# A change to a kernel

A Trainium2 kernel in raw Bass. Each change is traced through the code before it is run; then its result is given, and at the end why.

## The inputs

From the reference program:

~~~python
D_MODEL = 1024
BATCH = 1
SEQ = 2048
DEPTH = 2
DEC_BATCH = 8
DEC_SEQ = 16
PAST_LEN = 128
CHUNK = 64
N_PAST_CHUNKS = 8
PAST_BAND = N_PAST_CHUNKS * CHUNK
BAND = (N_PAST_CHUNKS + 1) * CHUNK
MIX_WIDTH = 3 * D_MODEL // 4
X_WIDTH = D_MODEL // 4
D_INNER = MIX_WIDTH + X_WIDTH
HD_A = 64
H_A = MIX_WIDTH // HD_A
REL_CLIP = 128
DK_B = 128
DV_B = 128
H_B = MIX_WIDTH // DK_B
H_X = 4
HD_X = X_WIDTH // H_X
N_MEM = 256
N_MIXERS = 2
N_A = (DEPTH + 1) // 2
N_B = DEPTH // 2
D_PROJ = 3 * MIX_WIDTH + X_WIDTH + D_INNER
EPS = 1e-6
NEG = -1e30
F32 = jnp.float32
kernel_name = 'hybrid_streaming_encoder_step'
_drawn_inputs = setup_inputs
def setup_inputs(seed: int = 0) -> dict:
    key = jax.random.key(seed)
    ks = jax.random.split(key, 18)
    band_len = min(PAST_BAND, PAST_LEN)
    def nrm(k, shape, s=1.0):
        return s * jax.random.normal(k, shape, F32)
    return {
        'x_prompt': nrm(ks[0], (BATCH, SEQ, D_MODEL)),
        'x_sample': nrm(ks[1], (DEC_BATCH, DEC_SEQ, D_MODEL)),
        'cache_a_k': nrm(ks[2], (N_A, DEC_BATCH, band_len, H_A, HD_A)),
        'cache_a_v': nrm(ks[3], (N_A, DEC_BATCH, band_len, H_A, HD_A)),
        'state_b': nrm(ks[4], (N_B, DEC_BATCH, H_B, DK_B, DV_B), 0.3),
        'cache_mem_k': nrm(ks[5], (DEPTH, DEC_BATCH, N_MEM, H_X, HD_X)),
        'cache_mem_v': nrm(ks[6], (DEPTH, DEC_BATCH, N_MEM, H_X, HD_X)),
        'mem_prompt': nrm(ks[7], (BATCH, N_MEM, D_MODEL)),
        'ln_g': 1.0 + nrm(ks[8], (DEPTH, D_MODEL), 0.02),
        'w_in': nrm(ks[9], (DEPTH, D_MODEL, D_PROJ), D_MODEL ** -0.5),
        'w_out': nrm(ks[10], (DEPTH, D_INNER, D_MODEL), D_INNER ** -0.5),
        'rel_bias_table': nrm(ks[11], (N_A, H_A, 2 * REL_CLIP + 1), 0.5),
        'lower_bounds': nrm(ks[12], (N_B, MIX_WIDTH)),
        'hgrn_norm_g': 1.0 + nrm(ks[13], (N_B, MIX_WIDTH), 0.02),
        'mem_norm_g': 1.0 + nrm(ks[14], (DEPTH, D_MODEL), 0.02),
        'w_mem_kv': nrm(ks[15], (DEPTH, D_MODEL, 2 * X_WIDTH), D_MODEL ** -0.5),
        'final_g': 1.0 + nrm(ks[16], (D_MODEL,), 0.02),
    }
def setup_inputs(seed=0):
    import zlib
    import numpy as np
    out = dict(_drawn_inputs(seed))
    spreads = {}
    factors = {'hgrn_norm_g': 6.024, 'mem_norm_g': 2.773, 'final_g': 2.858}
    for name, (base, spread) in spreads.items():
        noise = np.random.default_rng([zlib.crc32(name.encode()), seed]).standard_normal(out[name].shape)
        drawn = base * np.exp(spread * noise) if base else spread * noise
        out[name] = __import__('jax').numpy.asarray(drawn.astype(out[name].dtype))
    for name, factor in factors.items():
        out[name] = (out[name] * factor).astype(out[name].dtype)
    return out
~~~

## The kernel

This version passes the check below. Parts that the changes do not touch are left out, as marked.

~~~python
from contextlib import ExitStack
import concourse.bass as bass
from concourse import mybir
F32 = mybir.dt.float32
F32R = mybir.dt.float32r
U32 = mybir.dt.uint32
ALU = mybir.AluOpType
ACT = mybir.ActivationFunctionType
AX_X = mybir.AxisListType.X
P = 128
D = 1024
KD = D // P
SEQ = 2048
NT = SEQ // P
# ... lines 15 to 17 left out
MIX = 768
MG = MIX // P
HA, HD = 12, 64
HX = 4
NMEM = 256
XW = HX * HD
# ... lines 24 to 36 left out
def counted(eng, value):
    return value if isinstance(value, int) else eng.to_reg(value)
# ... lines 39 to 131 left out
def setup(nc, sem, sb_in, ps_in, v):
# ... lines 133 to 139 left out
    s_sq, s_ms, s_rs, s_xn, s_tp, s_ev, s_wg, s_kv, s_kvev, s_kt, s_ktev, s_lbx, s_lbe = (
        sem(f"su_{n}") for n in ("sq", "ms", "rs", "xn", "tp", "ev", "wg", "kv", "kvev", "kt", "ktev", "lbx", "lbe"))
    with ExitStack() as ctx:
# ... lines 143 to 153 left out
        kv = sb("kv", [P, 4, 2 * XW])
# ... lines 155 to 160 left out
        with nc.Block() as block:
            @block.sync
            def _(sp):
# ... lines 164 to 168 left out
                for i in range(4):
# ... lines 170 to 172 left out
                    for out, cols in ((mem_k_prompt, slice(0, XW)), (mem_v_prompt, slice(XW, 2 * XW))):
                        sp.dma_start(out[l, 0, rows].rearrange("p h d -> p (h d)"), kv[:, i, cols]).then_inc(s_out, 16)
# ... lines 175 to 177 left out
            def _(act):
# ... lines 179 to 186 left out
                for t in range(2):
                    nc.scalar.activation(sq[:], xm[:, t], ACT.Square, accum_out=ss[:, t:t + 1]).then_inc(s_sq, 1)
# ... lines 189 to 197 left out
                for i in range(4):
                    l, t = divmod(i, 2)
                    act.wait_ge(s_kv, i + 1)
                    nc.scalar.copy(kv[:, i], KV[i][:]).then_inc(s_kvev, 1)
# ... lines 202 to 222 left out
            def _(dve):
                link = Chain(dve, c_dve)
                dve.wait_ge(s_sq, 2)
                nc.vector.tensor_scalar(ms[:], ss[:], 1.0 / D, EPS, ALU.mult, ALU.add).then_inc(s_ms, 1)
                dve.wait_ge(s_rs, 1)
                for t in range(2):
                    nc.vector.tensor_scalar(xn[:, t], xm[:, t], rs[:, t:t + 1], None, ALU.mult).then_inc(s_xn, 1)
                dve.wait_ge(s_gm, 32)
                for l in range(2):
                    dve.wait_ge(s_wkv[l], 16)
                    for half in range(2):
                        ks = slice(4 * half, 4 * half + 4)
                        nc.vector.tensor_tensor(wkv[:, l, ks], wkv[:, l, ks],
                                                g_mem[:, l, ks].unsqueeze(2).to_broadcast([P, 4, 2 * XW]),
                                                ALU.mult).then_inc(s_wg, 1)
# ... lines 238 to 241 left out
                nc.vector.tensor_scalar(extv[:, 511:511 + 2 * CLIP], back, -1.0, None, ALU.mult).then_inc(s_extv, 1)
# ... lines 243 to 249 left out
                for i in range(4):
                    l, t = divmod(i, 2)
                    dve.wait_ge(s_kvev, i + 1)
                    nc.vector.tensor_copy(mem_v[:, l, t], kv[:, i, XW:2 * XW]).then_inc(c_dve, 1)
# ... lines 254 to 277 left out
def norm_transpose(nc, l, sem, sb_in, ps_in, x_of, ident, neg_half, xh, xl, ahead):
    s_in = [sem(f"nt{l}_in{i}") for i in range(4)]
    s_sq, s_ms, s_rs, s_xn, s_tp, s_hi, s_lo = (sem(f"nt{l}_{n}") for n in ("sq", "ms", "rs", "xn", "tp", "hi", "lo"))
    with ExitStack() as ctx:
        sb, ps = sb_in(ctx), ps_in(ctx)
        xt = [sb(f"nt{l}_x{i}", [P, D]) for i in range(4)]
# ... lines 284 to 289 left out
        def tiles(eng, body):
            sweep(eng, 0, NT - 4, 4, body)
            for t in range(NT - 4, NT + 1):
                body(t, t % 4)
        def exists(t):
            return not isinstance(t, int) or t <= TS
        with nc.Block() as block:
            @block.sync
            def _(sp):
                def body(t, p):
                    wait(sp, s_xn, t - 3)
                    sp.dma_start(xt[p][:], x_of(t)).then_inc(s_in[p], 16)
# ... lines 302 to 304 left out
            def _(act):
                def square(t, p):
# ... lines 307 to 309 left out
                    nc.scalar.activation(sq[:], xt[p][:], ACT.Square, accum_out=ss[:, p:p + 1]).then_inc(s_sq, 1)
# ... lines 311 to 328 left out
            def _(dve):
                def mean(t, p):
                    dve.wait_ge(s_sq, t + 1)
                    wait(dve, s_rs, t - 3)
                    nc.vector.tensor_scalar(ms[:, p:p + 1], ss[:, p:p + 1], 1.0 / D, EPS, ALU.mult, ALU.add).then_inc(s_ms, 1)
                def scale(t, p):
                    dve.wait_ge(s_rs, t + 1)
                    wait(dve, s_tp, t * 2 - 2)
                    nc.vector.tensor_scalar(xn[p % 2][:], xt[p][:], rs[:, p:p + 1], None, ALU.mult).then_inc(s_xn, 1)
# ... lines 338 to 363 left out
def project(nc, l, sem, sb_in, ps_in, xh, xl, w_pairs, first, g_ln, lb, lb1, proj, kgate):
# ... lines 365 to 375 left out
    with ExitStack() as ctx:
# ... lines 377 to 384 left out
        with nc.Block() as block:
# ... lines 386 to 406 left out
            def _(act):
# ... lines 408 to 412 left out
                for lo, hi, kind, scale in parts:
                    def body(c, p):
                        if not (isinstance(c, int) and c == NG - 1):
                            high(c + 1, 1 - p)
                        for b, (at, n) in enumerate(BLOCKS):
                            act.wait_ge(s_mm, c * NBLK + (b + 1))
                            wait(act, s_st[b], c * 16)
                            if kind == plain:
                                nc.scalar.mul(stage[b][:], acc[b][:, 0:n], scale).then_inc(s_stage, 1)
# ... lines 422 to 435 left out
            def _(dve):
                def low(c, p):
                    wait(dve, s_w, (c - p) * 8)
                    wait(dve, s_wl, c)
                    nc.vector.tensor_tensor(wg[:], wraw[:, :, p * P:(p + 1) * P],
                                            g_ln[:, l].unsqueeze(2).to_broadcast([P, KD, P]), ALU.mult).then_inc(s_wg, 1)
# ... lines 442 to 446 left out
                for lo, hi, kind, _ in parts:
                    def body(c, p):
# ... lines 449 to 452 left out
                        for b, (at, n) in enumerate(BLOCKS):
                            dve.wait_ge(s_sig, (c - lo + seen) * NBLK + (b + 1))
                            if kind == gate:
                                nc.vector.tensor_tensor(stage[b][:], acc[b][:, 0:n], stage[b][:], ALU.mult).then_inc(s_stage, 1)
                            else:
                                g = bass.ds(c - GK, 1)
                                nc.vector.tensor_scalar(stage2[b][:], stage2[b][:], lb1[:, g], None, ALU.mult)
                                nc.vector.tensor_scalar(stage[b][:], stage[b][:], lb1[:, g], lb[:, g],
                                                        ALU.mult, ALU.add).then_inc(s_stage, 1)
# ... lines 462 to 529 left out
    def __init__(self, col, tiles, split, score, bias, pv, heads=(0,), at=None):
        self.col, self.tiles, self.split, self.score, self.bias, self.pv = col, tiles, split, score, bias, pv
# ... lines 532 to 538 left out
        ins = nc.tensor.matmul(sc[rows, cols], q, k, start=True, stop=True)
# ... lines 540 to 549 left out
        ins = nc.scalar.activation(se[:, i * w:(i + 1) * w], src[:, i * w:(i + 1) * w], ACT.Exp, bias=minimum[:, i:i + 1],
                                   scale=-1.0, accum_out=total[:, h:h + 1])
# ... lines 552 to 555 left out
        ins = nc.tensor.transpose(tp[:, at:at + P], se[:, i * P:(i + 1) * P], ident[:])
# ... lines 557 to 578 left out
        ins = nc.tensor.matmul(ob[rows, col:col + HD], pt[:, i * P + cols.start:i * P + cols.stop], val,
                               start=first[sum_of(rows, i)] == n, stop=last[sum_of(rows, i)] == n)
# ... lines 581 to 592 left out
def sample_attention(nc, name, sem, sb_in, ps_in, ident, units_of, loads, o_s, bias_width, ahead, extra=None, later=None,
# ... lines 594 to 596 left out
    with ExitStack() as ctx:
# ... lines 598 to 606 left out
        OB = ps(f"{name}_OB", [P, 1024])
# ... lines 608 to 610 left out
        with nc.Block() as block:
# ... lines 612 to 624 left out
            def _(pe):
# ... lines 626 to 636 left out
                def values(u):
                    pe.wait_ge(s_eva, NR + u + 1)
                    pe.wait_ge(s_evd, NR + u + 1)
                    unit_pv(nc, units[u], pt[u % 2], OB).then_inc(s_pv, 1)
# ... lines 641 to 688 left out
            def _(act):
# ... lines 690 to 692 left out
                for n, (srcs, dst) in enumerate(turns):
                    act.wait_ge(s_tp, n + 1)
                    half = len(srcs) // 2
                    nc.scalar.copy(dst[0], (TP, OB)[n % 2][:, 0:half * P].rearrange("p (g n) -> p g n", n=P)).then_inc(s_eva, 1)
# ... lines 697 to 734 left out
def sample_band(nc, sem, sb_in, ps_in, v, o_s, ahead, later):
# ... lines 736 to 755 left out
    def extra(bufs, dve, s_bias):
# ... lines 757 to 763 left out
        for b in range(SB):
            ins = nc.vector.tensor_scalar(bias[:, :, 4 * P + b * SL:4 * P + (b + 1) * SL], tn[:], offn[:, b:b + 1], None,
                                          ALU.add)
# ... lines 767 to 775 left out
def sample_cross(nc, l, sem, sb_in, ps_in, v, o_s, ahead, side):
# ... lines 777 to 789 left out
    def units_of(bufs):
        kT, vals, q, off, bias = bufs
        flat = bias[:].rearrange("p b n -> p (b n)")
        return [halves(h, HD * (h % 2), h // 2, q, kT, None, vals, None, 8, 4, flat, MIX + h * HD) for h in range(HX)]
    def extra(bufs, dve, s_bias):
        kT, vals, q, off, bias = bufs
        link = Chain(dve, sem(f"{name}_cdve"))
        link(nc.vector.tensor_tensor(off[:], seqmask[:, 0:4], seqmask[:, 4:8], ALU.add))
        link(nc.vector.tensor_scalar(off[:], off[:], -BIG, BIG, ALU.mult, ALU.add))
        nc.vector.tensor_copy(bias[:], off[:].unsqueeze(2).to_broadcast([P, 4, 2 * P])).then_inc(s_bias, 1)
    sample_attention(nc, name, sem, sb_in, ps_in, ident, units_of, loads, o_s, 8 * P, ahead, extra, side=side)
def sample_hgrn(nc, sem, sb_in, ps_in, v, o_s, later):
    ident, proj, seqmask, neg_half = v["ident"], v["proj"], v["seqmask"], v["neg_half"]
    tok = slice(SEQ, NTOK)
    LEVELS = 5
    s_ld, s_st, s_tp, s_ev, s_lv, s_cp, s_qz, s_o, s_kz, s_kv, s_s, s_oc, s_sq, s_ms, s_rs, s_out, c_pool, c_dve = (
        sem(f"sh_{n}") for n in ("ld", "st", "tp", "ev", "lv", "cp", "qz", "o", "kz", "kv", "s", "oc", "sq", "ms", "rs",
                                 "out", "cpool", "cdve"))
    with ExitStack() as ctx:
        sb, ps = sb_in(ctx), ps_in(ctx)
        q, f, k, iT = (sb(f"sh_{n}", [P, MIX]) for n in ("q", "f", "k", "iT"))
        qm = {m: sb(f"sh_q{m}", [P, MIX]) for m in (1, 2, 4, 8, 16)}
        km = {m: sb(f"sh_k{m}", [P, MIX]) for m in (2, 4, 8, 16)}
        tm = {m: sb(f"sh_t{m}", [P, MIX // m]) for m in (2, 4, 8, 16)}
        qm[0], km[0], km[1], tm[1] = q, k, k, f
        am, inat, knat = (sb(f"sh_{n}", [P, MIX]) for n in ("a", "inat", "knat"))
# ... lines 816 to 819 left out
        sq = sb("sh_sq", [P, MIX])
        ssq, ms, rs = (sb(f"sh_{n}", [P, MG]) for n in ("ssq", "ms", "rs"))
        SC = [ps(f"sh_SC{i}", [P, 1024]) for i in range(2)]
        TP = ps("sh_TP", [P, 1024])
        OB = ps("sh_OB", [P, 1024])
        with nc.Block() as block:
# ... lines 826 to 858 left out
            def update(h, dve, link):
                dve.wait_ge(s_o, h + 1)
                link(nc.vector.tensor_tensor(st[:, :, h], st[:, :, h],
                                             tm[16][:, h * SB:(h + 1) * SB].unsqueeze(2).to_broadcast([P, SB, P]), ALU.mult))
                dve.wait_ge(s_kv, h + 1)
                for c in range(2):
                    bs = slice(4 * c, 4 * c + 4)
                    ins = nc.vector.tensor_tensor(st[:, bs, h], st[:, bs, h],
                                                  SC[h % 2][:, 512 * c:512 * c + 512].rearrange("p (b v) -> p b v", v=P), ALU.add)
                ins.then_inc(s_s, 1)
            @block.scalar
            def _(act):
                act.wait_ge(s_oc, 1)
                nc.scalar.activation(sq[:], o_s[:, 0:MIX], ACT.Square).then_inc(s_sq, 1)
            @block.vector
            def _(dve):
# ... lines 875 to 877 left out
                link(nc.vector.tensor_tensor(qm[1][:], q[:], f[:], ALU.mult))
                for m in (1, 2, 4, 8):
                    n = MIX // (2 * m)
# ... lines 881 to 885 left out
                    nc.vector.tensor_tensor(two(qm[2 * m])[:, :, 1], two(qm[m])[:, :, 1],
                                            tot[:, :, 0].to_broadcast([P, n, m]), ALU.mult)
                    nc.vector.tensor_tensor(two(km[2 * m])[:, :, 0], two(km[m])[:, :, 0],
                                            tot[:, :, 1].to_broadcast([P, n, m]), ALU.mult)
                    link(nc.vector.tensor_tensor(tm[2 * m][:].unsqueeze(2), tot[:, :, 0], tot[:, :, 1], ALU.mult))
# ... lines 891 to 893 left out
                for i in range(LEVELS):
                    dve.wait_ge(s_lv, i + 1)
                    nc.vector.copy_predicated(am[:].rearrange("p (c n) -> p c n", n=P),
                                              masks[:, i:i + 1].bitcast(U32).to_broadcast([P, MG, P]),
                                              SC[i % 2][:, 0:MIX].rearrange("p (h n) -> p h n", n=P)).then_inc(s_cp, 1)
# ... lines 899 to 904 left out
                for h in range(MG):
                    hs = slice(h * P, (h + 1) * P)
                    wait(dve, s_o, h - 1)
                    nc.vector.tensor_copy(bass.AP(qz[h % 2][:].tensor, 0, [[SB * P, P], [P + SL, SB], [1, SL]]),
                                          qm[16][:, hs].rearrange("p (b n) -> p b n", n=SL)).then_inc(s_qz, 1)
                    wait(dve, s_kv, h - 1)
                    nc.vector.tensor_tensor(kz[h % 2][:], knat[:, hs].unsqueeze(1).to_broadcast([P, SB, P]),
                                            seqmask[:].unsqueeze(2).to_broadcast([P, SB, P]), ALU.mult).then_inc(s_kz, 1)
# ... lines 913 to 915 left out
                nc.vector.tensor_copy(o_s[:, 0:512], OB[:, 0:512])
                nc.vector.tensor_copy(o_s[:, 512:MIX], OB[:, 512:MIX]).then_inc(s_oc, 1)
                dve.wait_ge(s_sq, 1)
                link(nc.vector.tensor_reduce(ssq[:], sq[:].rearrange("p (h d) -> p h d", d=P), AX_X, ALU.add))
                nc.vector.tensor_scalar(ms[:], ssq[:], 1.0 / P, EPS, ALU.mult, ALU.add).then_inc(s_ms, 1)
                dve.wait_ge(s_rs, 1)
                nc.vector.tensor_tensor(o_s[:, 0:MIX].rearrange("p (h d) -> p h d", d=P),
                                        o_s[:, 0:MIX].rearrange("p (h d) -> p h d", d=P),
                                        rs[:].unsqueeze(2).to_broadcast([P, MG, P]), ALU.mult)
            @block.tensor
            def _(pe):
# ... lines 927 to 934 left out
                for i in range(LEVELS):
                    wait(pe, s_cp, i - 1)
                    m = 0 if i == 0 else 1 << (i - 1)
                    for h in range(MG):
                        hs = slice(h * P, (h + 1) * P)
                        ins = nc.tensor.matmul(SC[i % 2][:, hs], km[m][:, hs], qm[m][:, hs], start=True, stop=True)
# ... lines 941 to 945 left out
                for h in range(MG):
                    hs = slice(h * P, (h + 1) * P)
                    pe.wait_ge(s_qz, h + 1)
                    nc.tensor.matmul(OB[:, hs], am[:, hs], inat[:, hs], start=True, stop=False)
                    for b in range(SB):
                        ins = nc.tensor.matmul(OB[:, hs], qz[h % 2][:, b * P:(b + 1) * P], st[:, b, h], start=False,
# ... lines 952 to 955 left out
                    for b in range(SB):
                        ins = nc.tensor.matmul(SC[h % 2][:, b * P:(b + 1) * P], kz[h % 2][:, b], inat[:, hs], start=True, stop=True)
                    ins.then_inc(s_kv, 1)
class SplitOutWeights:
# ... lines 960 to 983 left out
    def vector(self, dve, u):
        for k, g in self.rows(u):
            dve.wait_ge(self.s_h, k + 1)
            self.nc.vector.scalar_tensor_tensor(out=self.wol[:, k], in0=self.raw[k % self.BUFS][:], scalar=g,
                                                in1=self.woh[:, k].bitcast(F32), op0=ALU.mult, op1=ALU.subtract
# ... lines 989 to 1012 left out
def prompt(nc, l, sem, sb_in, ps_in, v, o_s, woh, wol, bias):
    ident, proj, mem_kT, mem_v, neg_half = (v[n] for n in ("ident", "proj", "mem_kT", "mem_v", "neg_half"))
    band = l == 0
    nm = f"pr{l}_"
    U = (HA if band else 0) + 1
    PRE, MID = 1, (0 if band else 1)
    PER_D, PER_A = PRE + 1 + MID + U, PRE + MID + U
# ... lines 1020 to 1026 stand in the diff
    s_ldx = [sem(nm + f"ldx{i}") for i in range(2)]
    s_stx = [sem.software(nm + f"stx{i}") for i in range(2)]
    LOADS = 3 if band else 5
    with ExitStack() as ctx:
        sb, ps = sb_in(ctx), ps_in(ctx)
        xq = [sb(nm + f"xq{i}", [P, 2, P]) for i in range(2)]
        gt = sb(nm + "gate", [P, KD, P])
        xt = [sb(nm + f"x{i}", [P, D]) for i in range(2)]
# ... lines 1035 to 1045 left out
        OB = ps(nm + "OB", [P, 1024])
        tT = sb(nm + "vT", [P, MG, P])
        if band:
            q = [sb(nm + f"q{i}", [P, MG, P]) for i in range(2)]
            kcur, kprev = sb(nm + "kcur", [P, MG, 512]), sb(nm + "kprev", [P, MG, 512])
            vcur, vprev = sb(nm + "vcur", [P, 4, MIX]), sb(nm + "vprev", [P, 4, MIX])
        else:
            qm = {m: sb(nm + f"q{m}", [P, MIX]) for m in (1, 2, 4, 8, 16, 32, 64, 128)}
            km = {m: sb(nm + f"k{m}", [P, MIX]) for m in (2, 4, 8, 16, 32, 64, 128)}
            tm = {m: sb(nm + f"t{m}", [P, MIX // m]) for m in (2, 4, 8, 16, 32, 64, 128)}
            q = [sb(nm + f"q0{i}", [P, MIX]) for i in range(2)]
            k1 = [sb(nm + f"k1{i}", [P, MIX]) for i in range(2)]
            t1 = [sb(nm + f"t1{i}", [P, MIX]) for i in range(2)]
            am = [sb(nm + f"a{i}", [P, MIX]) for i in range(2)]
            masks = sb(nm + "masks", [P, LEVELS, P])
            inat = sb(nm + "inat", [P, MIX])
            knat = sb(nm + "knat", [P, MIX])
            st = sb(nm + "state", [P, MIX])
            fg = sb(nm + "fg", [P, D])
            ssq = sb(nm + "ssq", [P, 16])
# ... lines 1066 to 1069 left out
            fr = sb(nm + "fr", [P, 2])
        def units(j, first_block, p):
            out = [cross_unit(xq[p], mem_kT[:, l], mem_v[:, l], HA if band else 0)]
            if band:
# ... lines 1074 to 1077 left out
                for h in range(HA):
                    g, po = h // 2, HD * (h % 2)
                    score, at = [], 0
                    while at < n:
# ... lines 1082 to 1085 left out
                        score.append((slice(at * P, end * P), ALL, q[p][po:po + HD, g],
                                      keys[at][0][po:po + HD, g, slot * P:(slot + end - at) * P]))
                        at = end
                    out.append(Unit(h * HD, n, (n + 1) // 2, score, bias[:, h, (5 - n) * P:],
                                    [(ALL, i, ALL, keys[i][1][:, keys[i][2], h * HD:(h + 1) * HD]) for i in range(n)],
                                    at=slice(h, h + 1)))
# ... lines 1092 to 1114 left out
        def tiles(eng, body):
            for j in range(4):
                body(j, j, 0)
            with eng.Fori(1, NT // 4) as b:
                for j in range(4):
                    body(b * 4 + j, j, b)
        with nc.Block() as block:
            @block.sync
            def _(sp):
                if not band:
                    sp.dma_start(fg[:], bass.AP(v["final_g"].tensor, 0, [[0, P], [1, D]])).then_inc(S["ldf"], 16)
                def cols(g, n, t):
                    return proj[g:g + n, :, bass.ds(t * P, P)].rearrange("g p n -> p g n")
                def body(t, j, b):
# ... lines 1129 to 1143 left out
                    if band:
                        if not first:
                            moved, scored = counted(sp, t - 3), counted(sp, t * U)
# ... lines 1147 to 1154 left out
                def load_x(t, p):
                    if not (isinstance(t, int) and t < 2):
                        sp.wait_ge(s_stx[p], (t - p) * 8)
                    sp.dma_start(xt[p][:], v["x_of"](t)).then_inc(s_ldx[p], 16)
                tiles(sp, body)
# ... lines 1160 to 1168 left out
            def level_masks(pool):
                link = Chain(pool, S["init"])
# ... lines 1171 to 1188 left out
            def _(pool):
# ... lines 1190 to 1194 left out
                def body(t, j, b):
# ... lines 1196 to 1199 left out
                    pool.wait_ge(S["xadd" if band else "out"], t + 1)
                    pool.dma_start(out_of(t), xt[p][:]).then_inc(s_stx[p], 16)
                def powers(pool, t, p, hgrn=True):
                    if hgrn:
                        pool.wait_ge(S["oms"], t + 1)
                        wait(pool, S["o"], t)
# ... lines 1206 to 1211 stand in the diff
                pool.wait_ge(S["xadd" if band else "out"], NT + 1)
                pool.dma_start(out_of(NT), xt[0][:]).then_inc(s_stx[0], 16)
                if not band:
                    pool.wait_ge(S["s"], NT)
                    pool.dma_start(v["b_state_prompt"][0, 0].rearrange("h k v -> k h v"),
# ... lines 1217 to 1227 left out
            def _(pe):
# ... lines 1229 to 1236 left out
                def project_half(n, c):
                    pe.wait_ge(S["yh"], n * 2 + (c - 1))
                    for low in (False, True):
                        if low:
                            pe.wait_ge(S["yl"], n * 2 + (c - 1))
                        for half in range(2):
                            cols = slice(half * 512, half * 512 + 512)
                            for k in range(4 * c, 4 * c + 4):
                                for a, w in ([(yl, woh)] if low else [(yh, woh), (yh, wol)]):
                                    ins = nc.tensor.matmul(OB[:, cols], a[:, k], w[:, k, cols],
# ... lines 1247 to 1249 left out
                def body(t, j, b):
# ... lines 1251 to 1253 left out
                    has_prev = not (isinstance(t, int) and t == 0)
                    def scores(u):
                        if band:
                            wait(pe, S["exp"], t * U + (u - 1))
                        else:
                            pe.wait_ge(S["cp"], t * 16 + 14)
                        unit_scores(nc, us[u], SC[bank(p, u)]).then_inc(S["sc"], 1)
                    def values(u):
                        pe.wait_ge(S["eva"], a_unit(t, u) + 1)
                        pe.wait_ge(S["evd"], d_unit(t, u) + 1)
                        if u == 0 and has_prev:
                            pe.wait_ge(S["xadd"], t)
                        ins = unit_pv(nc, us[u], pt_of(p, u), OB)
# ... lines 1267 to 1277 left out
                    if band:
                        scores(0)
                        if has_prev:
                            turn_outputs(t, o)
                        pe.wait_ge(s_ldk[p], (t - p) * 8 + 16)
                        if has_prev:
                            pe.wait_ge(S["kc"], t)
                        scores(1)
                        if has_prev:
                            project_half(t, 0)
                            project_half(t, 1)
                        for u in range(U):
# ... lines 1290 to 1295 left out
                            elif has_prev:
# ... lines 1297 to 1301 left out
                    def level(i):
# ... lines 1303 to 1307 left out
                        else:
                            pe.wait_ge(S["cp"], t * 16 + 2 * (i - 1))
                        if i:
                            pe.wait_ge(S["hst"], t * 8 + i)
                        if i > 1:
                            pe.wait_ge(S["hcp"], t * 7 + (i - 1))
                        for h in range(MG):
                            at = (h % 3) * P + 512 * (h // 3)
                            hs = slice(h * P, (h + 1) * P)
                            ins = nc.tensor.matmul(SC[i % 2][:, at:at + P], k_of(m, p)[:, hs], q_of(m, p)[:, hs],
                                                   start=True, stop=True)
                            if h % 3 == 2:
                                ins.then_inc(S["lv"], 1)
# ... lines 1321 to 1323 left out
                    if has_prev:
                        turn_outputs(t, o)
                    level(3)
                    if has_prev:
# ... lines 1328 to 1330 left out
                    if has_prev:
# ... lines 1332 to 1335 left out
                    pe.wait_ge(S["hst"], t * 8 + 8)
                    pe.wait_ge(S["hcp"], t * 7 + 7)
                    turn(lambda g: km[128][:, g * P:(g + 1) * P], d_mid(t), t * PER_A + PRE)
                    pe.wait_ge(S["cp"], t * 16 + 16)
                    if has_prev:
                        pe.wait_ge(S["xadd"], t)
                        pe.wait_ge(S["s"], t)
                    else:
                        pe.wait_ge(S["init"], N_INIT)
                    for h in range(MG):
                        hs = slice(h * P, (h + 1) * P)
                        nc.tensor.matmul(OB[:, hs], am[p][:, hs], inat[:, hs], start=True, stop=False)
                        ins = nc.tensor.matmul(OB[:, hs], qm[128][:, hs], st[:, hs], start=False, stop=True)
                    ins.then_inc(S["hv"], 1)
# ... lines 1350 to 1353 left out
                    for h in range(MG):
                        at = (h % 3) * P + 512 * (h // 3)
                        hs = slice(h * P, (h + 1) * P)
                        ins = nc.tensor.matmul(SC[1][:, at:at + P], knat[:, hs], inat[:, hs], start=True, stop=True)
                    ins.then_inc(S["kv"], 1)
                    values(0)
                tiles(pe, body)
# ... lines 1361 to 1368 left out
            def _(dve):
                def outputs(t):
# ... lines 1371 to 1374 left out
                    for at, heads in ((0, 8), (8, 8)) if band else ((HA, HX),):
                        cs = slice(at * HD, (at + heads) * HD)
                        of = at if band else 0
                        ins = nc.vector.tensor_tensor(o[:, cs].rearrange("p (h d) -> p h d", d=HD),
                                                      OB[:, cs].rearrange("p (h d) -> p h d", d=HD),
                                                      rs[:, of:of + heads].unsqueeze(2).to_broadcast([P, heads, HD]), ALU.mult)
                    ins.then_inc(S["o"], 1)
                def outputs_copy(t):
                    dve.wait_ge(S["hv"], t + 1)
# ... lines 1384 to 1392 stand in the diff
                    for c in range(2):
                        hs, cs = slice(c * 4, 4 + c * 2), slice(c * 512, 512 + c * 256)
                        nc.vector.tensor_tensor(o[:, cs].rearrange("p (h d) -> p h d", d=P),
                                                (o if c else OB)[:, cs].rearrange("p (h d) -> p h d", d=P),
                                                rs6[:, hs].unsqueeze(2).to_broadcast([P, 4 - 2 * c, P]), ALU.mult)
                def gate(t, sample=False):
# ... lines 1399 to 1401 left out
                    for c in range(2):
                        cs = slice(c * 512, (c + 1) * 512)
                        nc.vector.tensor_tensor(y[:, cs], TP[:, cs], gt[:, 4 * c:4 * c + 4].rearrange("p k n -> p (k n)"),
                                                ALU.mult).then_inc(S["evd" if c else "yg"], 1)
                def low_parts(n):
                    for c in range(2):
                        cs = slice(c * 512, (c + 1) * 512)
                        dve.wait_ge(S["yh"], n * 2 + (c - 1))
                        nc.vector.tensor_tensor(yl[:, 4 * c:4 * c + 4].rearrange("p k n -> p (k n)"), y[:, cs],
                                                yh[:, 4 * c:4 * c + 4].bitcast(F32).rearrange("p k n -> p (k n)"),
                                                ALU.subtract).then_inc(S["yl"], 1)
                def add(n, p):
                    dve.wait_ge(S["op"], n)
                    dve.wait_ge(s_ldx[p], (n - 1 - p) * 8 + 16)
                    for c in range(2):
                        ins = nc.vector.tensor_tensor(xt[p][:, c * 512:(c + 1) * 512], xt[p][:, c * 512:(c + 1) * 512],
                                                      OB[:, c * 512:(c + 1) * 512], ALU.add)
                    ins.then_inc(S["xadd"], 1)
                def final_mean(n):
# ... lines 1421 to 1430 stand in the diff
                    us = units(j, first, p)
                    has_prev = not (isinstance(t, int) and t == 0)
                    def low_min(u):
                        scored = counted(dve, t * U + (u + 1))
                        if band:
                            dve.wait_ge(S["bias"], 1)
                        dve.wait_ge(S["sc"], scored)
                        unit_min(nc, us[u], SC[bank(p, u)], se[bank(p, u)], mn[:, us[u].at]).then_inc(S["min"], 1)
                    if not band:
                        dve.wait_ge(s_ld[p], (t - p) * 8 * LOADS + 16 * LOADS)
                        nc.vector.tensor_tensor(qm[1][:], q[p][:], t1[p][:], ALU.mult).then_inc(S["hst"], 1)
                    elif has_prev:
                        outputs(t)
                    if band and has_prev:
# ... lines 1445 to 1449 left out
                    nc.vector.tensor_copy(dst[:, 384:MIX], TP[:, 512:896]).then_inc(S["evd"], 1)
                    if band:
                        low_min(0)
                        if has_prev:
# ... lines 1454 to 1456 left out
                        if has_prev:
                            add(t, 1 - p)
# ... lines 1459 to 1463 left out
                    else:
                        def step(i):
                            m = 1 << (i - 1)
                            dve.wait_ge(S["hst"], t * 8 + i)
                            wait(dve, S["hcp"], t * 7 + (i - 1))
                            n = MIX // (2 * m)
# ... lines 1470 to 1472 left out
                            nc.vector.tensor_tensor(two(qm[2 * m])[:, :, 1], two(q_of(m, p))[:, :, 1],
                                                    tot_m[:, :, 0].to_broadcast([P, n, m]), ALU.mult)
                            nc.vector.tensor_tensor(two(km[2 * m])[:, :, 0], two(k_of(m, p))[:, :, 0],
                                                    tot_m[:, :, 1].to_broadcast([P, n, m]), ALU.mult)
                            nc.vector.tensor_tensor(tm[2 * m][:].unsqueeze(2), tot_m[:, :, 0], tot_m[:, :, 1], ALU.mult
                                                    ).then_inc(S["hst"], 1)
                        def place(i):
                            for c in range(2):
                                made = counted(dve, t * 16 + (2 * i + c + 1))
                                placed = counted(dve, t * 16 + (2 * i + c - 1))
                                dve.wait_ge(S["init"], N_INIT)
                                dve.wait_ge(S["lv"], made)
                                if i:
                                    dve.wait_ge(S["cp"], placed)
                                hs = slice(c * 384, c * 384 + 384)
                                nc.vector.copy_predicated(am[p][:, hs].rearrange("p (h n) -> p h n", n=P),
                                                          masks[:, i:i + 1].bitcast(U32).to_broadcast([P, 3, P]),
# ... lines 1490 to 1498 stand in the diff
                            gate(t)
                        step(3)
                        place(2)
                        if has_prev:
                            low_parts(t)
                        for i in range(4, LEVELS):
                            step(i)
                            place(i - 1)
                        if has_prev:
                            add(t, 1 - p)
                        place(LEVELS - 1)
                        if has_prev:
                            final_mean(t)
                        low_min(0)
                        dve.wait_ge(S["tp"], d_mid(t) + 1)
                        nc.vector.tensor_copy(knat[:, 384:MIX], TP[:, 512:896]).then_inc(S["evd"], 1)
# ... lines 1515 to 1522 stand in the diff
                            at = (h % 3) * P + 512 * (h // 3)
                            hs = slice(h * P, (h + 1) * P)
# ... lines 1525 to 1547 stand in the diff
                    act.wait_ge(S["yg"], n)
                    for c in range(2):
                        if c:
                            act.wait_ge(S["evd"], d_y(NT) + 2 if sample else d_y(n) + 1)
                        nc.scalar.copy(yh[:, 4 * c:4 * c + 4].rearrange("p k n -> p (k n)"), y[:, c * 512:(c + 1) * 512]
                                       ).then_inc(S["yh"], 1)
                def final_square(n, p):
# ... lines 1555 to 1568 stand in the diff
                    p = j % 2
                    us = units(j, first, p)
                    has_prev = not (isinstance(t, int) and t == 0)
                    def exp(u):
                        act.wait_ge(S["min"], t * U + (u + 1))
                        unit_exp(nc, us[u], SC[bank(p, u)], se[bank(p, u)], mn[:, us[u].at], tot[:, us[u].at]
# ... lines 1575 to 1580 left out
                    if band:
                        if has_prev:
# ... lines 1583 to 1592 left out
                    else:
                        act.wait_ge(s_ld[p], (t - p) * 8 * LOADS + 16 * LOADS)
                        def carry(i):
                            m = 1 << (i - 1)
                            act.wait_ge(S["hst"], t * 8 + i)
                            wait(act, S["hcp"], t * 7 + (i - 1))
# ... lines 1599 to 1601 left out
                            nc.scalar.copy(two(km[2 * m])[:, :, 1], two(k_of(m, p))[:, :, 1]).then_inc(S["hcp"], 1)
                        carry(1)
                        carry(2)
                        if has_prev:
                            y_high(t)
                        for i in range(3, LEVELS):
                            carry(i)
                        if has_prev:
                            final_square(t, 1 - p)
# ... lines 1611 to 1616 stand in the diff
                tiles(act, body)
# ... lines 1618 to 1626 stand in the diff
         (2, 1, 256, 4, 64), (2, 1, 256, 4, 64), (1, 8, 16, 12, 64), (1, 8, 16, 12, 64), (1, 8, 6, 128, 128)]
def kernel(**inputs):
    import numpy as _np
    import concourse.bacc as _bacc
    from concourse import mybir as _mybir
    from concourse.bass_utils import run_bass_kernel_spmd as _run
# ... lines 1633 to 1643 left out
~~~

## The check

Each version is built for the chip and then run in the instruction-level simulator with its race detector on. The run must end, and the outputs must be finite and agree with the reference within bounds. A version can fail by a data race, a semaphore race, a deadlock, NaN or inf, wrong values, a read of memory that it has not written, or a refusal by the build. The simulator fills memory that was never written with NaN and refuses most reads of bytes that still belong to an earlier tile.

## Change 1, to the kernel above

~~~diff
--- before.py
+++ after.py
@@ -1020,7 +1020,7 @@
     LEVELS = 8
     both = ["tp", "eva", "evd", "sc", "min", "exp", "pv", "rs", "o", "yg", "yh", "yl", "op", "xadd", "ldg"]
     of_layer = (["vc", "kc", "bias"] if band else
-                ["out", "ldf", "fsq", "fms", "frs", "hq", "hst", "hcp", "hv", "ocp", "lv", "cp", "kv", "s", "osq", "oms", "ors", "init"])
+                ["out", "ldf", "fsq", "fms", "frs", "fsc", "hst", "hcp", "hv", "ocp", "lv", "cp", "kv", "s", "osq", "oms", "ors", "init"])
     S = {n: sem(nm + n) for n in both + of_layer}
     s_ld = [sem(nm + f"ld{i}") for i in range(2)]
     s_ldk = [sem(nm + f"ldk{i}") for i in range(2 if band else 0)]
@@ -1206,6 +1206,10 @@
                         nc.gpsimd.tensor_tensor(rs6[:, 0:MG], ms6[:, 0:MG], neg_half[:, 0:MG], ALU.pow).then_inc(S["ors"], 1)
                     pool.wait_ge(S["fms"], t + 1)
                     nc.gpsimd.tensor_tensor(fr[:, 0:1], fm[:, 0:1], neg_half[:, 0:1], ALU.pow).then_inc(S["frs"], 1)
+                    scaled = counted(pool, t + 1)
+                    pool.wait_ge(S["ldf"], 16)
+                    pool.wait_ge(S["fsc"], scaled)
+                    nc.gpsimd.tensor_tensor(xt[p][:], xt[p][:], fg[:], ALU.mult).then_inc(S["out"], 1)
                 tiles(pool, body)
                 if not band:
                     powers(pool, NT, 0, hgrn=False)
@@ -1384,9 +1388,6 @@
                     nc.vector.tensor_copy(o[:, 512:MIX], OB[:, 512:MIX]).then_inc(S["ocp"], 1)
                 def outputs_mean(t):
                     dve.wait_ge(S["osq"], t + 1)
-                    nc.vector.tensor_reduce(ssq[:, 0:MG], y[:, 0:MIX].rearrange("p (h d) -> p h d", d=P), AX_X, ALU.add
-                                            ).then_inc(S["hq"], 1)
-                    dve.wait_ge(S["hq"], t + 1)
                     nc.vector.tensor_scalar(ms6[:, 0:MG], ssq[:, 0:MG], 1.0 / P, EPS, ALU.mult, ALU.add).then_inc(S["oms"], 1)
                 def outputs_norm(t):
                     dve.wait_ge(S["ors"], t + 1)
@@ -1421,10 +1422,6 @@
                     dve.wait_ge(S["fsq"], n)
                     wait(dve, S["frs"], n - 1)
                     nc.vector.tensor_scalar(fm[:, 0:1], fs[:, 0:1], 1.0 / D, EPS, ALU.mult, ALU.add).then_inc(S["fms"], 1)
-                def final_scale(n, p):
-                    dve.wait_ge(S["frs"], n)
-                    nc.vector.scalar_tensor_tensor(out=xt[p][:], in0=xt[p][:], scalar=fr[:, 0:1], in1=fg[:],
-                                                   op0=ALU.mult, op1=ALU.mult).then_inc(S["out"], 1)
                 def body(t, j, b):
                     first = isinstance(b, int)
                     p = j % 2
@@ -1490,9 +1487,10 @@
                                                           SC[i % 2][:, 512 * c:512 * c + 384].rearrange("p (h n) -> p h n", n=P)
                                                           ).then_inc(S["cp"], 1)
                         step(1)
+                        place(0)
                         if has_prev:
+                            outputs_norm(t - 1)
                             outputs(t)
-                        place(0)
                         step(2)
                         place(1)
                         if has_prev:
@@ -1515,8 +1513,6 @@
                         outputs_copy(t)
                         dve.wait_ge(S["tp"], d_unit(t, 0) + 1)
                         unit_evac_high(us[0], nc.vector.tensor_copy, pt[0], TP).then_inc(S["evd"], 1)
-                        if has_prev:
-                            final_scale(t, 1 - p)
                         outputs_mean(t)
                         dve.wait_ge(S["kv"], t + 1)
                         for h in range(MG):
@@ -1525,23 +1521,20 @@
                             ins = nc.vector.scalar_tensor_tensor(out=st[:, hs], in0=st[:, hs], scalar=tm[128][:, h:h + 1],
                                                                  in1=SC[1][:, at:at + P], op0=ALU.mult, op1=ALU.add)
                         ins.then_inc(S["s"], 1)
-                        outputs_norm(t)
+                tiles(dve, body)
                 if not band:
-                    dve.wait_ge(S["ldf"], 16)
-                tiles(dve, body)
+                    outputs_norm(NT - 1)
                 outputs(NT)
                 gate(NT)
                 low_parts(NT)
                 add(NT, 1)
                 if not band:
                     final_mean(NT)
-                    final_scale(NT, 1)
                 gate(NT, sample=True)
                 low_parts(NT + 1)
                 add(NT + 1, 0)
                 if not band:
                     final_mean(NT + 1)
-                    final_scale(NT + 1, 0)
             @block.scalar
             def _(act):
                 def y_high(n, sample=False):
@@ -1555,14 +1548,18 @@
                     act.wait_ge(S["xadd"], n)
                     wait(act, S["fms"], n - 1)
                     nc.scalar.activation(y[:], xt[p][:], ACT.Square, accum_out=fs[:, 0:1]).then_inc(S["fsq"], 1)
+                def final_scale(n, p):
+                    act.wait_ge(S["frs"], n)
+                    nc.scalar.mul(xt[p][:], xt[p][:], fr[:, 0:1]).then_inc(S["fsc"], 1)
                 def out_square(t):
                     act.wait_ge(S["hv"], t + 1)
                     wait(act, S["fsq"], t)
-                    for c in range(2):
-                        cs = slice(c * 512, 512 + c * 256)
-                        if c:
+                    for h in range(MG):
+                        hs = slice(h * P, (h + 1) * P)
+                        if h == 4:
                             act.wait_ge(S["ocp"], t + 1)
-                        ins = nc.scalar.activation(y[:, cs], (o if c else OB)[:, cs], ACT.Square)
+                        ins = nc.scalar.activation(y[:, hs], (OB if h < 4 else o)[:, hs], ACT.Square,
+                                                   accum_out=ssq[:, h:h + 1])
                     ins.then_inc(S["osq"], 1)
                 def body(t, j, b):
                     first = isinstance(b, int)
@@ -1611,6 +1608,8 @@
                         act.wait_ge(S["tp"], d_mid(t) + 1)
                         nc.scalar.copy(knat[:, 0:384], TP[:, 0:384]).then_inc(S["eva"], 1)
                         exp(0)
+                        if has_prev:
+                            final_scale(t, 1 - p)
                         act.wait_ge(S["tp"], d_unit(t, 0) + 1)
                         unit_evac_low(us[0], nc.scalar.copy, pt[0], TP).then_inc(S["eva"], 1)
                         out_square(t)
@@ -1618,9 +1617,11 @@
                 y_high(NT)
                 if not band:
                     final_square(NT, 1)
+                    final_scale(NT, 1)
                 y_high(NT + 1, sample=True)
                 if not band:
                     final_square(NT + 1, 0)
+                    final_scale(NT + 1, 0)
 _INS = ['x_prompt', 'x_sample', 'cache_a_k', 'cache_a_v', 'state_b', 'cache_mem_k', 'cache_mem_v', 'mem_prompt',
         'ln_g', 'w_in', 'w_out', 'rel_bias_table', 'lower_bounds', 'hgrn_norm_g', 'mem_norm_g', 'w_mem_kv', 'final_g']
 _OUTS = [(1, 2048, 1024), (8, 16, 1024), (1, 1, 512, 12, 64), (1, 1, 512, 12, 64), (1, 1, 6, 128, 128),
~~~

### Trace

1. The diff, hunk by hunk.
 - Semaphore list: `hq` out, `fsc` in; the count stays the same.
 - Pool `powers`: after `frs`, waits `ldf` 16 and `fsc` t+1, then writes `xt[p] * fg`, incrementing `out`.
 - DVE `outputs_mean`: the reduce of `y` into `ssq` and its `hq` wait go.
 - DVE `final_scale` goes, with its `frs` wait.
 - DVE body: `place(0)` moves before `outputs(t)`; `outputs_norm(t - 1)` comes between them, moved from the previous body's end.
 - Tail: `outputs_norm(NT - 1)` added; the DVE `ldf` wait and the `final_scale` calls removed.
 - ACT: new `final_scale` incrementing `fsc`; `out_square` becomes six Squares with `accum_out=ssq[:, h:h+1]`; `final_scale(t, 1 - p)` goes after `exp(0)`, plus two tail calls.

2. Indices of `xt`. ACT at body t=1 (p=1) scales n=1 in `xt[0]` and raises `fsc` to 1. Pool's `powers` for t=0 waits `fms` 1 and `fsc` 1 and needs `xt[0]`, the tile that `dma_start(out_of(t), xt[p][:])` stores for t=0. In the middle, t=9 gives n=9, `xt[0]`; Pool t=8, p=0, agrees. At the end n=16 uses `xt[1]` (Pool t=15) and n=17 uses `xt[0]`, with `powers(pool, NT, 0, hgrn=False)`. The body's call of `powers` is left out; the printed tail call uses the same convention.

3. Can Pool multiply before ACT has finished, or the store read too early? ACT's `.then_inc(S["fsc"], 1)` precedes Pool's wait for t+1. Pool's product raises `out` to t+1, and `pool.wait_ge(... "out", t + 1)` precedes the DMA. In the old code `out` t+1 already needed `frs` t+1 from `powers`, so `powers` must stand before that wait. `fg` is covered by Pool's own `ldf` wait, and DVE no longer reads it.

4. Is `fr` safe? Pool writes it for n, ACT reads it after `frs` n, and Pool's write for n+1 comes after its own wait for `fsc` n. `fm` is kept by `wait(dve, S["frs"], n - 1)`. `xt` was read by `final_square(n)`, whose `fsq` leads through `fms` and `frs` to ACT's wait, so the in-place write is ordered. The reload waits on `s_stx`, which follows the product.

5. Operands. The multiply on Pool has fp32 SBUF operands, never PSUM. `nc.scalar.mul(xt, xt, fr[:, 0:1])` gives a per-partition scale; the Trainium skill's ScalarE page allows scale as a [128,1] pointer operand. The printed uses of `mul` pass floats, so the builder accepting an access pattern there is a small remaining doubt. `ssq` is [P, 16] and columns 0 to 5 are written. Printed uses of `accum_out` need no prior clearing.

6. Who writes `ssq` before `ms6` is formed? All six Squares stand before `ins.then_inc(S["osq"], 1)` on the last; ScalarE is strict FIFO by the Trainium skill's PSUM page, and DVE waits `osq` t+1. Could `out_square(t+1)` overwrite `ssq` while `outputs_mean(t)` reads? It waits `hv` t+2; PE issued that after `pe.wait_ge(S["s"], t+1)`, and DVE raises `s` to t+1 after `outputs_mean(t)`. Closed.

7. `out_square` sources: h 0..3 cover OB columns 0:512, bank 0; h 4 and 5 cover o 512:768, after `ocp` t+1. DVE's `outputs_copy` reads OB bank 1 only, so ACT and DVE use different banks. The sums cover exactly the 128 columns each old reduce covered.

8. `y` loses its DVE reader. `gate(t+1)` overwrites `y` after DVE has waited `osq` t+1 in `outputs_mean(t)`. `final_square(t+1)` waits `xadd`, raised after `low_parts`. `out_square` still waits `fsq` t. No free access remains.

9. The moved norm. `outputs_norm(t-1)` waits `ors` t and reads OB 0:512 written by the matmuls of tile t-1. Who writes bank 0 meanwhile? `values(0)` writes columns from 768, in bank 1. `project_half` writes both banks, but its `yh` comes from `yg` of `gate(t)`, later in DVE's order. The next `hv` matmuls wait `xadd` t. ACT's read of bank 0 ended before `osq`, hence before `ors`.

10. Does anything rely on the norm being finished earlier? PE transposes `o` in `turn_outputs(t, o)`; its own wait is left out. The old norm had no increment, so the signal for it had to be a later DVE one, and `outputs(t)` raising `o` still follows it. Pool's rewrite of `rs6` for t waits `o` t, after the norm of t-1 in DVE's FIFO. `ms6` is rewritten in `outputs_mean(t)`, after `ors` t. At t=0 `has_prev` is false; the first loop trip, t=4, norms tile 3; the tail norms tile 15 on `ors` 16.

11. Could `place(0)` before `outputs(t)` deadlock? It needs `lv` from level(0). Level(1) and above need `hst` already given or given by step(1); level(3), needing `hst` t*8+3, stands behind `turn_outputs`. DVE reaches `outputs(t)` after level(0) alone. Level(0)'s exact wait is left out, but it concerns SC, not the `o` buffer. `cp` and `lv` counts keep their order.

12. Is there a cycle through Pool? Body t: ACT final_square(t) gives `fsq`; DVE gives `fms` t; Pool, having passed `oms` t in the preceding tile, gives `frs` t; ACT after `exp(0)` gives `fsc` t; Pool gives `out`, stores, and proceeds to `oms` t+1, which needs `out_square(t)`, after `final_scale` on ACT. DVE's next norm waits `ors` t+1, which needs only those. `exp(0)` needs DVE's `low_min(0)`, which itself waits only for `sc`; DVE reaches it behind waits for `ors` t and `frs` t-1, and Pool gives both before it waits for `fsc` t. In the tail, ACT's `final_scale(NT,1)` needs `frs` 16 from `fms` 16, raised before the sample gate. `y_high(NT+1)` follows, then `fsq` 17, `fms` 17, `frs` 17, `fsc` 17 and `out` 17. No cycle.

13. Weighing: no printed line shows a fault. The riskiest access is the late read of OB bank 0 and rewrite of `o` by `outputs_norm(t - 1)`; it is closed by `outputs(t)` following in the DVE FIFO and raising `o`, while `wait(pool, S["o"], t)` guards `rs6`. Doubt remains over unseen waits of PE and the Pool call's argument. The forecast is a pass.

Verdict before the run: it passes the check (chance of passing: 84 in 100).

### Result

The version passed the check.

## Why change 1 passed

A near version was refused by the build:

~~~text
ValueError: I-12148: Engine Pool is invalid for TensorScalarPtr instruction. Must be DVE. A scalar_tensor_tensor runs only on the Vector engine (DVE), and the compiler refuses the program. Use nc.vector.scalar_tensor_tensor
  line 1214, in _: tiles(pool, body)
  line 1117, in tiles: body(j, j, 0)
  line 1199, in body: powers(pool, t, p)
  line 1210, in powers: nc.gpsimd.scalar_tensor_tensor(out=xt[p][:], in0=xt[p][:], scalar=fr[:, 0:1], in1=fg[:],
~~~

From that version to this one (the hunks that bear on the fault; 2 others are left out):

~~~diff
--- before.py
+++ after.py
@@ -1021,5 +1021,5 @@
     both = ["tp", "eva", "evd", "sc", "min", "exp", "pv", "rs", "o", "yg", "yh", "yl", "op", "xadd", "ldg"]
     of_layer = (["vc", "kc", "bias"] if band else
-                ["out", "ldf", "fsq", "fms", "frs", "hst", "hcp", "hv", "ocp", "lv", "cp", "kv", "s", "osq", "oms", "ors", "init"])
+                ["out", "ldf", "fsq", "fms", "frs", "fsc", "hst", "hcp", "hv", "ocp", "lv", "cp", "kv", "s", "osq", "oms", "ors", "init"])
     S = {n: sem(nm + n) for n in both + of_layer}
     s_ld = [sem(nm + f"ld{i}") for i in range(2)]
@@ -1207,9 +1207,8 @@
                     pool.wait_ge(S["fms"], t + 1)
                     nc.gpsimd.tensor_tensor(fr[:, 0:1], fm[:, 0:1], neg_half[:, 0:1], ALU.pow).then_inc(S["frs"], 1)
-                    pool.wait_ge(S["frs"], t + 1)
-                    nc.gpsimd.scalar_tensor_tensor(out=xt[p][:], in0=xt[p][:], scalar=fr[:, 0:1], in1=fg[:],
-                                                   op0=ALU.mult, op1=ALU.mult).then_inc(S["out"], 1)
-                if not band:
+                    scaled = counted(pool, t + 1)
                     pool.wait_ge(S["ldf"], 16)
+                    pool.wait_ge(S["fsc"], scaled)
+                    nc.gpsimd.tensor_tensor(xt[p][:], xt[p][:], fg[:], ALU.mult).then_inc(S["out"], 1)
                 tiles(pool, body)
                 if not band:
@@ -1548,4 +1549,7 @@
                     wait(act, S["fms"], n - 1)
                     nc.scalar.activation(y[:], xt[p][:], ACT.Square, accum_out=fs[:, 0:1]).then_inc(S["fsq"], 1)
+                def final_scale(n, p):
+                    act.wait_ge(S["frs"], n)
+                    nc.scalar.mul(xt[p][:], xt[p][:], fr[:, 0:1]).then_inc(S["fsc"], 1)
                 def out_square(t):
                     act.wait_ge(S["hv"], t + 1)
@@ -1605,4 +1609,6 @@
                         nc.scalar.copy(knat[:, 0:384], TP[:, 0:384]).then_inc(S["eva"], 1)
                         exp(0)
+                        if has_prev:
+                            final_scale(t, 1 - p)
                         act.wait_ge(S["tp"], d_unit(t, 0) + 1)
                         unit_evac_low(us[0], nc.scalar.copy, pt[0], TP).then_inc(S["eva"], 1)
@@ -1612,7 +1618,9 @@
                 if not band:
                     final_square(NT, 1)
+                    final_scale(NT, 1)
                 y_high(NT + 1, sample=True)
                 if not band:
                     final_square(NT + 1, 0)
+                    final_scale(NT + 1, 0)
 _INS = ['x_prompt', 'x_sample', 'cache_a_k', 'cache_a_v', 'state_b', 'cache_mem_k', 'cache_mem_v', 'mem_prompt',
         'ln_g', 'w_in', 'w_out', 'rel_bias_table', 'lower_bounds', 'hgrn_norm_g', 'mem_norm_g', 'w_mem_kv', 'final_g']
~~~

The easiest place to break was the final scaling of `xt[p]`, moved off DVE. The near version did it in one Pool instruction, `nc.gpsimd.scalar_tensor_tensor`. The build refused it with "Engine Pool is invalid for TensorScalarPtr instruction. Must be DVE"; that engine rule comes from the message.

This version splits the product. ACT runs `nc.scalar.mul(xt[p][:], xt[p][:], fr[:, 0:1])` after `act.wait_ge(S["frs"], n)`. Pool then runs a plain `tensor_tensor` with `fg`, on SBUF operands only.

The split creates a cross-engine dependency on `xt[p]`. ACT's `.then_inc(S["fsc"], 1)` and Pool's `pool.wait_ge(S["fsc"], scaled)` order it, with `scaled` equal to t+1. Pool's product raises `out`, and `pool.wait_ge(S["xadd" if band else "out"], t + 1)` holds the store. The `fsc` wait also stops Pool from rewriting `fr` before ACT has read it. The `ldf` wait now stands on Pool, the only engine that reads `fg`.

The delayed norm holds because `outputs_norm(t - 1)` precedes `outputs(t)` on DVE, and `wait(pool, S["o"], t)` keeps Pool from overwriting `rs6` early. `ssq` stays safe through PE's wait on `s`, which DVE raises after `outputs_mean`.

On a chip. No chip run of this version is shown, and a pass in the simulator leaves that open.

The trace in hindsight. The forecast was right. Steps 3 to 5 decided it: the `fsc` and `out` chain and the legal operands. Steps 6, 9 and 10 closed the risks of `ssq` and of the late norm.

Step 11 is false in "Level(1) and above need hst already given or given by step(1)": level(3) needs t*8+3, which `step(2)` gives. It is also false in "after level(0) alone": `outputs_norm(t - 1)` first waits for `ors` t. Step 8's "`y` loses its DVE reader" is too broad: `low_parts` still reads `y` on DVE, and only the reduce in `outputs_mean` is gone.

Step 5's "pass floats" was a guess, since the values of `scale` are left out. The pass settles that the builder takes `fr[:, 0:1]` in `mul`. The near message prints `powers(pool, t, p)`, which settles the argument doubt of steps 2 and 13. Steps 10 and 11 rested partly on left-out PE waits.

To carry over. When a fused scale is moved off DVE, check that each replacement instruction is legal on its engine, and that a semaphore orders the halves, the reuse of the scalar and the final store.
